# A change to a kernel

A Trainium2 kernel in raw Bass. Each change is traced through the code before it is run; then its result is given, and at the end why.

## The inputs

From the reference program:

~~~python
D_MODEL = 1024
BATCH = 1
SEQ = 256
DEPTH = 2
DEC_BATCH = 8
DEC_SEQ = 8
PAST_LEN = 256
PAGE_SIZE = 128
N_RET_LAYERS = DEPTH // 2
N_MOBA_LAYERS = DEPTH - N_RET_LAYERS
RET_HEADS = 4
RET_DK = D_MODEL // RET_HEADS
RET_DV = 2 * RET_DK
RET_VW = RET_HEADS * RET_DV
RET_CHUNK = 128
ROPE_BASE = 10000.0
MOBA_HEADS = 8
MOBA_HD = D_MODEL // MOBA_HEADS
MOBA_W = MOBA_HEADS * MOBA_HD
MOBA_BLOCK = 256
MOBA_TOPK = 3
MOBA_Q_BLOCK = 64
REL_BUCKETS = 32
REL_MAX_DIST = 128
EPS = 1e-6
kernel_name = "yoco_retention_moba_step"
_drawn_inputs = setup_inputs
def setup_inputs(seed: int = 0) -> dict:
    key = jax.random.key(seed)
    ks = jax.random.split(key, 20)
    n_pages = PAST_LEN // PAGE_SIZE
    n_used = DEC_BATCH * n_pages
    n_phys = n_used + n_used // 4
    def nrm(k, shape, scale):
        return jax.random.normal(k, shape, jnp.float32) * scale
    def gain(k, shape):
        return 1.0 + 0.02 * jax.random.normal(k, shape, jnp.float32)
    ret_in_w = 2 * RET_HEADS * RET_DK + 2 * RET_VW
    return {
        "x_prompt": nrm(ks[0], (BATCH, SEQ, D_MODEL), 1.0),
        "x_sample": nrm(ks[1], (DEC_BATCH, DEC_SEQ, D_MODEL), 1.0),
        "state_ret": nrm(ks[2], (N_RET_LAYERS, DEC_BATCH, RET_HEADS, RET_DK, RET_DV), RET_DK ** -0.5),
        "cache_k": nrm(ks[3], (n_phys, PAGE_SIZE, MOBA_HEADS, MOBA_HD), 1.0),
        "cache_v": nrm(ks[4], (n_phys, PAGE_SIZE, MOBA_HEADS, MOBA_HD), 1.0),
        "page_table": jax.random.permutation(ks[5], n_phys)[:n_used].reshape(DEC_BATCH, n_pages).astype(jnp.int32),
        "ret_norm_w": gain(ks[6], (N_RET_LAYERS, D_MODEL)),
        "ret_w_in": nrm(ks[7], (N_RET_LAYERS, D_MODEL, ret_in_w), D_MODEL ** -0.5),
        "ret_gn_w": gain(ks[8], (N_RET_LAYERS, RET_HEADS, RET_DV)),
        "ret_w_out": nrm(ks[9], (N_RET_LAYERS, RET_VW, D_MODEL), RET_VW ** -0.5),
        "kv_norm_w": gain(ks[10], (D_MODEL,)),
        "w_kv": nrm(ks[11], (D_MODEL, 2 * MOBA_W), D_MODEL ** -0.5),
        "k_norm_w": gain(ks[12], (MOBA_HD,)),
        "moba_norm_w": gain(ks[13], (N_MOBA_LAYERS, D_MODEL)),
        "moba_w_in": nrm(ks[14], (N_MOBA_LAYERS, D_MODEL, 2 * MOBA_W), D_MODEL ** -0.5),
        "q_norm_w": gain(ks[15], (N_MOBA_LAYERS, MOBA_HD)),
        "moba_w_out": nrm(ks[16], (N_MOBA_LAYERS, MOBA_W, D_MODEL), MOBA_W ** -0.5),
        "rel_bias": nrm(ks[17], (REL_BUCKETS, MOBA_HEADS), 0.5),
    }
def setup_inputs(seed=0):
    import zlib
    import numpy as np
    out = dict(_drawn_inputs(seed))
    spreads = {}
    factors = {'ret_gn_w': 5.472,
     'kv_norm_w': 2.907,
     'k_norm_w': 3.073,
     'moba_norm_w': 8.0,
     'q_norm_w': 8.0}
    for name, (base, spread) in spreads.items():
        noise = np.random.default_rng([zlib.crc32(name.encode()), seed]).standard_normal(out[name].shape)
        drawn = base * np.exp(spread * noise) if base else spread * noise
        out[name] = __import__('jax').numpy.asarray(drawn.astype(out[name].dtype))
    for name, factor in factors.items():
        out[name] = (out[name] * factor).astype(out[name].dtype)
    return out
~~~

## The kernel

This version passes the check below. Parts that the changes do not touch are left out, as marked.

~~~python
import math
from contextlib import ExitStack
import numpy as np
import concourse.bass as bass
from concourse import mybir
F32 = mybir.dt.float32
F32R = mybir.dt.float32r
I32 = mybir.dt.int32
ALU = mybir.AluOpType
ACT = mybir.ActivationFunctionType
AX = mybir.AxisListType
P = 128
D = 1024
KT = D // P
TP, TS = 256, 64
T = TP + TS
NSEQ, NEW = 8, 8
RH, DK, DV = 4, 256, 512
MH, HD = 8, 128
PAST, PAGE = 256, 128
NPG = PAST // PAGE
EPS = 1e-6
MASKED = -1e30
BUCKETS, MAX_DIST = 32, 128
CW = 2048
RAW = 3
NST = 8
NCP = 4
FAR = PAST + NEW - 1
LINE = 392
TOK = [(0, P), (P, P), (TP, TS)]
PAIRED = ("rv", "mk", "mv", "mo")
TILES = {"rq": 2, "rk": 2, "rv": 3, "rg": 2, "ro": 2, "mq": 2, "mk": 3, "mv": 3, "mg": 2, "mo": 3}
LOG_DECAY = [math.log1p(-(2.0 ** (-5 - h))) for h in range(RH)]
C_COS, C_SIN = 0, T
C_DS = 2 * T
C_QD = C_DS + RH * TS
C_KDP = C_QD + RH * TS
C_KDS = C_KDP + 2 * RH
C_SEL = C_KDS + RH
C_SB = C_SEL + TS
C_DT = C_SB
C_N = C_DT + RH * TP
def shape_constants():
    half = DK // 2
    inv = np.float32(10000.0) ** (-np.arange(half, dtype=np.float32) / half)
    pos = np.concatenate([np.arange(TP), PAST + np.tile(np.arange(NEW), NSEQ)]).astype(np.float32)
    ang = (pos[None, :] * inv[:, None].astype(np.float32)).astype(np.float32).astype(np.float64)
    lg = np.array(LOG_DECAY)
    scale = DK ** -0.5
# ... lines 51 to 77 left out
def kp_banks(n):
    return (6, 7) if n % 2 else (3, 4)
def sb_bank(pair):
    return (6, 3, 5, 5)[pair]
def tile_order(kind, a, b):
    return (2, 0, 1) if (kind, a, b) == ("mo", 1, 1) else tuple(range(TILES[kind]))
def make_schedule():
    chunks, steps, use, used = [], [], {}, [0] * 8
    def fill(bank, *key):
        use[(*key, bank)] = used[bank]
        used[bank] += 1
    tiles, tile_bank = [0], {}
    def chunk(kind, a, b, gaps):
        c = len(chunks)
        chunks.append((kind, a, b))
        steps.append(("CHUNK", c))
        paired, n = kind in PAIRED, TILES[kind]
        starts = {0: 0} if n == 3 else {0: 0, 1: 2}
        mids = {0: 1, 1: 2, 2: 3} if n == 3 else {0: 1, 1: 3}
        size = KT // 2 if paired else KT
        whole = c + 1 if paired and b == 0 else c
        for i in tile_order(kind, a, b):
            if i in starts:
                steps.append(("WS", c + 1, starts[i]))
            if whole == c and paired:
                at = tile_bank[c, i]
            else:
                at = tile_bank[whole, i] = tiles[0] % 3
                tiles[0] += 1
                fill(at, "TILE", whole, i)
            mid, end = gaps[i] if i < len(gaps) and isinstance(gaps[i], tuple) else ([], gaps[i] if i < len(gaps) else [])
            cut = size // 2 if mid else 0
            if mid:
                steps.append(("MM", c, i, at, 0, cut))
            if i in mids:
                steps.append(("WS", c + 1, mids[i]))
            for s in mid:
                add(*s)
            steps.append(("MM", c, i, at, cut, size))
            if whole == c:
                steps.append(("TILE", c, i, at))
            for s in end:
                add(*s)
        steps.append(("ENDCHUNK", c))
# ... lines 122 to 139 left out
            fill(7, "OSM")
        if s == ("NS", 1):
            fill(5, "NORM", 1)
        if s == ("QS", 0):
            fill(7, "QSS")
        steps.append(s)
    def states(h):
        return [[("XC", h, 0)], [("UP", h, 0)], [("UP", h, 1)], [("XC", h, 1)], [("UP", h, 2)], [("UP", h, 3)],
                [("FX", h), ("GNA", h), ("SG", h)], [("US", h)], [("SS", h)], [("SR", h), ("SM", h)]]
    for kt in range(KT):
        fill(kt, "X", kt)
    steps.append(("X",))
    steps.append(("NORM", 0))
    for h in range(RH):
        u = states(h - 1) if h else [[]] * 10
        chunk("rq", h, 0, u[0:2] if h else [([("RP",)], []), [("ST", 0)]])
        chunk("rk", h, 0, u[2:4] if h else [[("BT",)], []])
        chunk("rv", h, 0, u[4:7])
        chunk("rv", h, 1, u[7:10])
        chunk("rg", h, 0, [[("KT", h)], [("SC", h)] + ([("SH", h - 1)] if h in (1, 2) else [])])
        chunk("rg", h, 1, [[("OP", h)], [("SF", h), ("OSI", h)]])
    def halves(g):
        return [(g[2 * n], g[2 * n + 1]) for n in range(len(g) // 2)]
    g = [[] for _ in range(32)]
    for at, step in ((0, ("XC", 3, 0)), (1, ("SH", 2)), (2, ("XC", 3, 1)), (4, ("FX", 3)), (4, ("GNA", 3)), (5, ("SG", 3)),
                     (6, ("SS", 3)), (8, ("SR", 3)), (9, ("SM", 3)), (11, ("SH", 3)), (13, ("UP", 3, 0)), (16, ("UP", 3, 1)),
                     (19, ("UP", 3, 2)), (22, ("UP", 3, 3)), (24, ("US", 3))):
        g[at].append(step)
    for n in range(KT - 1):
        g[18 + 2 * n] += [("SQ", n), ("W", n)]
        if n % 2:
            g[20 + 2 * n].append(("NS", n))
# ... lines 172 to 174 left out
    for n in range(8):
        chunk("ro", n // 4, n % 4, g[2 * n:2 * n + 2])
    add("W", KT - 1)
    add("SQ", KT - 1)
    mid = [[("NS", KT - 1)]] + [[("ME", n)] + ([("QS", n - 2)] if n >= 2 else []) for n in range(MH - 1)]
    end = [[("RMS",)]] + [[] for _ in range(MH - 1)]
    for kt in range(KT + 1):
        end[1 + (kt + 1) // 2].append(("NB", kt))
    end[6].append(("ST", 1))
    g = [(mid[n], end[n]) for n in range(MH)]
    for c in range(4):
        chunk("mq", c, 0, g[2 * c:2 * c + 2])
    g = [[] for _ in range(30)]
    g[0] += [("ME", 7), ("QS", 5)]
    g[1].append(("QS", 6))
    g[2] += [("QS", 7), ("QR",)]
    for n in range(8):
        at = 2 + 3 * n
        if n:
            g[at] += [("KS", 2 * n - 2), ("KS", 2 * n - 1)]
        if n == 4:
            g[at].append(("SE",))
        g[at] += [("KP", 2 * n), ("KP", 2 * n + 1)]
    g[16].append(("KX", 0))
    g[18].append(("KX", 1))
    g[25] += [("KS", 14), ("KS", 15)]
    g[26].append(("KX", 2))
    g[27].append(("KX", 3))
    g[28] += [("SN",), ("SA", 0), ("SA", 1)]
    g[29] += [("SD", 0), ("SD", 1)]
    g = halves(g)
    for c in range(4):
        chunk("mk", c // 2, c % 2, g[3 * c:3 * c + 3])
    chunk("mv", 0, 0, g[12:15])
    g = [[] for _ in range(34)]
    for n, at in enumerate((6, 6, 9, 9, 12, 12, 15, 15, 21, 21, 24, 24, 27, 27, 30, 30)):
        g[at].append(("PV", n))
    g[0].append(("SB", 0))
    g[1] += [("SB", 1), ("SA", 2)]
    g[2] += [("SA", 3), ("SD", 2)]
    g[3].append(("SD", 3))
# ... lines 216 to 218 left out
        for lag, kind in ((4, "A"), (7, "B"), (9, "C")):
# ... lines 220 to 233 left out
def build(nc, a):
# ... lines 235 to 237 left out
    with ctx:
        def sb(name, shape, dt=F32, stack=ctx):
            return stack.enter_context(nc.sbuf_tensor(name, shape, dt))
        def sem(name):
            return ctx.enter_context(nc.semaphore(name))
# ... lines 243 to 253 left out
        wcols = sb("wcols", [P, 48])
        eps = sb("eps", [P, 2])
        rsb = sb("rsb", [P, T])
        rms = sb("rms", [P, 4])
        pages = sb("pages", [1, NSEQ * NPG], I32)
        W_RET, W_KV, W_MOBA, W_GN, W_Q = 0, 8, 16, 24, 40
        ret = ExitStack()
        def rb(name, shape, dt=F32):
            return sb(name, shape, dt, ret)
        st = rb("st", [P, NST, 2 * DV])
        cst = rb("cst", [P, C_SB])
        dt = rb("dt", [P, TP])
        rin = rb("rin", [P, T])
        raw_qk = rb("raw_qk", [P, 2, 2, T])
# ... lines 268 to 294 left out
        def mb(name, shape, dt=F32):
            return sb(name, shape, dt, moba)
# ... lines 297 to 326 left out
        bank = [ctx.enter_context(nc.psum_tensor(f"bank{i}", [P, 512], F32)) for i in range(8)]
        v_rows = nc.dram_tensor("v_rows", (NSEQ, 4, NEW, DV), F32, kind="Internal").ap()
        k_rows = nc.dram_tensor("k_rows", (NSEQ, 4, NEW, DK), F32, kind="Internal").ap()
        one_line = nc.dram_tensor("bias_line", (MH, LINE), F32, kind="Internal").ap()
        scratch = nc.dram_tensor("bias_lines", (P, MH, LINE), F32, kind="Internal").ap()
        x_loaded = [sem(f"x_loaded{t}") for t in range(3)]
        eye_loaded, wrow_loaded, cst_loaded = sem("eye_loaded"), sem("wrow_loaded"), sem("cst_loaded")
        roots_done, diag_done, wcols_done = sem("roots_done"), sem("diag_done"), sem("wcols_done")
# ... lines 335 to 338 left out
        bank_read = [sem(f"bank_read{i}") for i in range(8)]
# ... lines 340 to 374 left out
            def __init__(self, eng, s):
                self.eng, self.s, self.n = eng, s, 0
            def __call__(self, ins):
                ins.then_inc(self.s, 1)
                self.n += 1
            def wait(self):
                self.eng.wait_ge(self.s, self.n)
        def await_free(pe, b, *key):
            if use[(*key, b)]:
                pe.wait_ge(bank_read[b], use[(*key, b)])
        def await_full(eng, b, *key):
            eng.wait_ge(bank_full[b], use[(*key, b)] + 1)
        def await_read(eng, b, *key):
            eng.wait_ge(bank_read[b], use[(*key, b)] + 1)
        def await_lo(eng, c, n):
            if c == 0 and n >= 2:
                eng.wait_ge(first_lo_done, n - 1)
            else:
                eng.wait_ge(w_lo_done, 4 * c + n + 1 - (2 if c else 0))
        def await_ks(eng, n):
            if n < 0:
                return
            if n % 8 == 7:
                await_full(eng, 5, "PS", n // 8)
            else:
                eng.wait_ge(ks_done, n + 1 - (n + 1) // 8)
        def window(n, bb):
            return wide[:, n, 24 * bb:24 * bb + 32]
        def x_pieces(c):
            return KT // 2 if chunks[c][0] in PAIRED else KT
        hi_parts = [s for s in steps if s[0] in ("YA", "PG")]
        lo_parts = [s for s in steps if s[0] in ("YB", "PG")]
        def y_hi(*step):
            return 3 * KT + hi_parts.index(step) + 1
        def y_lo(*step):
            return 3 * KT + lo_parts.index(step) + 1
        def await_ret_over(eng):
            for s in range(RH * NSEQ - NST, RH * NSEQ):
                eng.wait_ge(st_stored[s % NST], 16 * (s // NST + 1))
            eng.wait_ge(fin_stored, 16 * RH)
            eng.wait_ge(y_lo_done, RH)
        def qz_at(d):
            flat = qz[:, 256 * d:256 * d + 272].rearrange("p (g x) -> p g x", x=136)
            return flat[:, :, 0:P].rearrange("p g (j m) -> p g j m", m=32)[:, :, :, 0:NEW]
        def y_now(h):
            return raw_qk.ap().rearrange("p a e t -> p (a e) t") if h == 2 else scr[:, 0:4, :]
        def y_parts(h):
            k0 = 4 * (h % 2)
            hi, lo = (ym_hi, ym_lo) if h < 2 else (xn_hi, xn_lo)
            return hi[:, k0:k0 + 4, 0:T], lo[:, k0:k0 + 4, :]
        def up_bank(b, d):
            return (6, 7, 3, 4)[2 * (b % 2) + d]
        def tile_use(kind, i):
            c = [k for k, x in enumerate(chunks) if x[0] == kind and (kind not in PAIRED or x[2])][i // TILES[kind]]
            return next((s[3], *s[:3]) for s in steps if s[:3] == ("TILE", c, i % TILES[kind]))
        def await_chunk_used(eng, c):
            if chunks[c][0] in PAIRED and chunks[c][2] == 0:
                eng.wait_ge(pair_half, sum(x[0] in PAIRED and x[2] == 0 for x in chunks[0:c + 1]))
            else:
                await_full(eng, *next((s[3], *s[:3]) for s in steps if s[:3] == ("TILE", c, TILES[chunks[c][0]] - 1)))
# ... lines 435 to 448 left out
        def chunk_view(buf, c, s):
            return buf[:, s, :].rearrange("p (k n) -> p k n", k=x_pieces(c))
# ... lines 451 to 453 left out
        def out_rows(name):
            p, s = a[f"{name}_prompt"], a[f"{name}_sample"]
            if name != "y":
                p, s = p.rearrange("b t h d -> b t (h d)"), s.rearrange("b t h d -> b t (h d)")
            return [p[0, 0:P], p[0, P:TP], s.rearrange("b t d -> (b t) d")]
# ... lines 459 to 461 left out
        def _(sp):
            n_stored = [0]
            skew = MH * LINE - 1
            def store(dst, src):
                sp.dma_start(dst, src).then_inc(stored, 16)
                n_stored[0] += 16
            def load_chunk(c):
                if c >= nchunks:
                    return
                if c >= RAW:
                    await_lo(sp, c - RAW, 1)
                    await_lo(sp, c - RAW, 3)
                to, src = chunk_view(w_raw, c, c % RAW), chunk_source(c)
                if c == 0:
                    sp.dma_start(to[:, 0:KT // 2], src[:, 0:KT // 2]).then_inc(first_w_loaded, 16)
                    to, src = to[:, KT // 2:KT], src[:, KT // 2:KT]
                sp.dma_start(to, src).then_inc(w_loaded[c % RAW], 16)
            def load_state(s):
                if s >= RH * NSEQ:
                    return
                if s >= NST:
                    sp.wait_ge(st_stored[s % NST], 16 * (s // NST))
                elif s < 3:
                    await_full(sp, KT - 1, "X", KT - 1)
                    sp.wait_ge(roots_done, 2)
                sp.dma_start(st[:, s % NST, :].rearrange("p (k e) -> p k e", k=2),
                             st_dram[s % NSEQ, s // NSEQ]).then_inc(st_loaded[s % NST], 16)
            def store_state(s):
                for d in range(2):
                    await_read(sp, up_bank(s, d), "UP", s // NSEQ, s % NSEQ // 2)
                sp.dma_start(st_out[s % NSEQ, s // NSEQ],
                             st[:, s % NST, :].rearrange("p (k e) -> p k e", k=2)).then_inc(st_stored[s % NST], 16)
            def load_pair(pair):
                load_state(2 * pair)
                load_state(2 * pair + 1)
            def store_pair(pair):
                store_state(2 * pair)
                store_state(2 * pair + 1)
            def load_page(n):
                m, vals = n % 16, n >= 16
                if n >= 16 + NCP:
                    sp.wait_ge(pv_done, n - 15 - NCP)
                elif n >= NCP:
                    await_full(sp, kp_banks(n - NCP)[1], "KP", n - NCP)
                page = sp.value_load(pages[0:1, m:m + 1], min_val=0, max_val=a["cache_k"].shape[0] - 1)
                src = a["cache_v"] if vals else a["cache_k"]
                sp.dma_start(cache[:, n % NCP, :], src[bass.ds(page, 1)].rearrange("o p h d -> p (o h d)"))\
                    .then_inc(cache_loaded[n % NCP], 16)
            for t, (c0, m) in enumerate(TOK):
                sp.dma_start(st[0:m, t, :], x_rows[t]).then_inc(x_loaded[t], 16)
                if t == 0:
                    sp.dma_start(eye[:, :], a["c_eye"]).then_inc(eye_loaded, 16)
            sp.wait_ge(x_loaded[1], 16)
            load_chunk(0)
            load_chunk(1)
            sp.dma_start(cst[:, :], a["c_ret"][:, 0:C_SB]).then_inc(cst_loaded, 16)
            sp.dma_start(dt[:, :], a["c_ret"][:, C_DT:C_DT + TP]).then_inc(dt_loaded, 16)
            sp.dma_start(hot[:, :], a["c_hot"]).then_inc(table_loaded, 16)
            sp.dma_start(relb[:, :], a["rel_bias"]).then_inc(table_loaded, 16)
            for step in steps:
                kind = step[0]
                if kind == "CHUNK":
                    c = step[1]
                    load_chunk(c + 2)
                    if c == 3:
                        await_read(sp, 6, "BT")
                        sp.dma_start(one_line, line[:, :]).then_inc(line_stored, 16)
                        sp.dma_start(pages[:, :], a["page_table"].rearrange("b n -> (b n)").rearrange("(o n) -> o n", o=1))\
# ... lines 530 to 608 left out
                elif kind == "KX" and step[1] % 2 == 0:
                    p = step[1] // 2
                    for t, (c0, m) in enumerate(TOK):
                        await_read(sp, *tile_use("mk", 3 * p + t))
                        sp.dma_start(k_out[t][:, 512 * p:512 * p + 512], rows[0:m, t, :]).then_inc(rows_stored, 16)
                elif kind == "SN":
# ... lines 615 to 617 left out
                elif kind == "YA" and step[1] == 0:
                    for t in range(3):
                        await_read(sp, *tile_use("mv", 3 + t))
                    for t, (c0, m) in enumerate(TOK):
                        store(v_out[t], mvp[:, t, :] if t < 2 else mvs[0:TS, :])
                elif kind == "TILE" and chunks[step[1]][0] == "mo":
                    p, t = chunks[step[1]][1], step[2]
                    await_read(sp, *tile_use("mo", 3 * p + t))
                    sp.dma_start(y_out[t][:, 512 * p:512 * p + 512], rows[0:TOK[t][1], t, :]).then_inc(rows_stored, 16)
            for s in range(RH * NSEQ - NST, RH * NSEQ):
# ... lines 628 to 632 left out
        def _(pe):
            def close(mm, b):
                mm.then_inc(bank_full[b], 1)
            def project(step):
# ... lines 637 to 642 left out
                if c == 0:
                    if i == 1:
                        return
                    tiles = [(0, b), (1, tile_use("rq", 1)[0])]
                    await_free(pe, *tile_use("rq", 1))
                if base + k0 == 0:
                    await_free(pe, b, "TILE", whole, i)
# ... lines 650 to 696 left out
            for step in steps:
                kind = step[0]
                if kind == "X":
                    pe.wait_ge(eps_done, 1)
                    for n in range(5):
                        pe.matmul(bank[7][:, 0:TP], qz[:, 0:P], qz[:, 0:TP], start=True, stop=True)
                    pe.wait_ge(eye_loaded, 16)
                    for t, (c0, m) in enumerate(TOK):
                        pe.wait_ge(x_loaded[t], 16)
                        for kt in range(KT):
                            mm = pe.transpose(bank[kt][:, c0:c0 + m], st[0:m, t, P * kt:P * kt + P], ident[0:m, 0:m])
                            if t == 2 and kt == 3:
                                pe.wait_ge(wrow_loaded, 16 * 5)
                                mm = pe.transpose(bank[3][:, 384:425], wrow[:, :], ident[0:41, 0:41])
                            if t == 2 and kt < KT - 1:
                                close(mm, kt)
                    for n in range(4):
                        mm = pe.matmul(bank[7][:, 384:512], qz[:, 0:P], qz[:, 0:P], start=True, stop=True)
                    close(mm, 7)
                elif kind == "RP":
                    pe.wait_ge(diag_done, 1)
                    await_free(pe, 3, *step)
                    for t, (c0, m) in enumerate(TOK):
                        mm = pe.matmul(bank[3][:, c0:c0 + m], ones[0:m, :], diag[0:m, t, 0:m], start=True, stop=True)
                    close(mm, 3)
                elif kind == "NS":
                    kt = step[1]
                    if kt == 1:
                        await_free(pe, 5, "NORM", 1)
                    if kt < KT - 2:
                        pe.wait_ge(pair_sum_done, kt // 2 + 1)
                    else:
# ... lines 729 to 753 left out
                elif kind == "OP":
                    h = step[1]
                    await_read(pe, 5, "SC", h)
                    for i in range(3 * h, 3 * h + 3):
                        await_read(pe, *tile_use("rv", i))
                    for e in range(4):
                        b = 6 + e // 2
# ... lines 761 to 947 left out
        def _(act):
            done = Steps(act, act_steps)
            def lower_half(dst, b):
                act.activation(dst, bank[b][TS:P, :], ACT.Copy).then_inc(half_done, 1)
            def split_hi(c, n):
                if c >= nchunks:
                    return
                if c == 0 and n == 0:
                    act.wait_ge(first_w_loaded, 16)
                elif n == (2 if c == 0 else 0):
                    act.wait_ge(w_loaded[c % RAW], 16 * (c // RAW + 1))
                    if c >= 2:
                        await_chunk_used(act, c - 2)
                part = slice(CW // 4 * n, CW // 4 * (n + 1))
                act.activation(w_hi[:, c % 2, part], w_raw[:, c % RAW, part], ACT.Copy).then_inc(w_hi_done, 1)
            for r0, name, n in ((W_RET, "ret_norm_w", 8), (W_KV, "kv_norm_w", 8), (W_MOBA, "moba_norm_w", 8),
                                (W_GN, "ret_gn_w", 16), (W_Q, "q_norm_w", 1)):
                v = a[name]
                v = {1: lambda: v, 2: lambda: v.rearrange("a n -> (a n)"),
                     3: lambda: v.rearrange("a h n -> (a h n)")}[len(v.shape)]()
                act.dma_start(wrow[r0:r0 + n, :], v.rearrange("(r p) -> r p", p=P)).then_inc(wrow_loaded, 16)
            act.wait_ge(eps_done, 1)
            nk = 0
            for step in steps:
# ... lines 972 to 974 left out
                elif kind == "XC" and step[2] == 1:
                    await_full(act, 5, "UR", step[1])
                    act.activation(cross[:, :], bank[5][:, :], ACT.Copy).then_inc(bank_read[5], 1)
                elif kind == "OSI":
                    await_full(act, 5, *step)
                    act.activation(scr[:, 0:4, TP:T], bank[5][:, 0:4 * TS].rearrange("p (e i) -> p e i", e=4), ACT.Copy)\
                        .then_inc(bank_read[5], 1)
                elif kind == "W":
                    kt = step[1]
                    await_read(act, *tile_use("ro", KT + kt))
                    if kt == 0:
                        await_full(act, *tile_use("ro", KT - 1))
                    act.activation(ym_hi[:, kt, :], xT[:, kt, :], ACT.Copy, scale=wcols[:, W_MOBA + kt:W_MOBA + kt + 1])\
                        .then_inc(x_hi_done, 1)
                elif kind == "SQ":
                    kt = step[1]
                    await_read(act, *tile_use("ro", KT + kt))
                    if kt == 0:
                        act.wait_ge(y_lo_done, RH)
                    act.activation(scr[:, kt, :], xT[:, kt, :], ACT.Square).then_inc(sq_done, 1)
                elif kind == "RMS":
                    await_full(act, 5, "NORM", 1)
                    act.activation(rsb[:, :], bank[5][:, 0:T], ACT.Sqrt, bias=eps[:, 0:1], scale=1.0 / D)\
                        .then_inc(bank_read[5], 1)
                elif kind == "NB":
# ... lines 1000 to 1002 left out
                    if kt == 0:
                        await_full(act, *tile_use("ro", 2 * KT - 1))
                    act.wait_ge(unsplit_done, kt + 1)
                    act.activation(xn_hi[:, kt, 0:T], scr[:, kt, :], ACT.Copy).then_inc(x_hi_done, 1)
                elif kind == "ST":
                    n = step[1]
                    act.wait_ge(x_lo_done, (8, 24, y_lo("PG", 0), y_lo("PG", 1))[n])
                    if n:
                        await_full(act, *tile_use(*(("rv", 11), ("mv", 5), ("mv", 5))[n - 1]))
                    ks_at = slice(0, KT) if n < 2 else slice(4 * n - 8, 4 * n - 4)
                    act.activation(xn_hi[:, ks_at, T:T + TS], xn_lo[:, ks_at, TP:T].bitcast(F32), ACT.Copy).then_inc(stack_done, 1)
                elif kind == "ME":
                    head = step[1]
                    await_read(act, *tile_use("mq", head))
                    if head >= 2:
                        act.wait_ge(qs_done, head - 1)
# ... lines 1019 to 1027 left out
                elif kind == "X":
                    done(act.activation(rms[:, 3:4], eps[:, 0:1], ACT.Sqrt))
                    flat = scr.ap().rearrange("p k t -> p (k t)")
                    for t in range(2):
                        act.wait_ge(x_loaded[t], 16)
                        done(act.activation(flat[:, D * t:D * t + D], st[:, t, :], ACT.Square, accum_out=rms[:, t:t + 1]))
                elif kind == "NORM":
                    def scaled(kt):
                        if kt < 2:
                            await_read(act, kt, "X", kt)
                        else:
                            await_full(act, kt, "X", kt)
                        src = xT[:, kt, :] if kt < 2 else bank[kt][:, 0:T]
                        act.activation(xn_hi[:, kt, 0:T], src, ACT.Copy,
                                       scale=wcols[:, W_RET + kt:W_RET + kt + 1]).then_inc(x_hi_done, 1)
                    def keep(kt):
                        act.wait_ge(x_lo_done, kt + 1)
                        act.activation(xT[:, kt, :], bank[kt][:, 0:T], ACT.Copy).then_inc(bank_read[kt], 1)
                    act.wait_ge(x_loaded[2], 16)
                    flat = raw_qk.ap().rearrange("p a b t -> p (a b t)")
                    done(act.activation(flat[0:TS, 0:D], st[0:TS, 2, :], ACT.Square, accum_out=rms[0:TS, 2:3]))
                    done.wait()
                    act.activation(rms[:, 0:2], rms[:, 0:2], ACT.Sqrt, bias=eps[:, 0:1], scale=1.0 / D).then_inc(roots_done, 1)
                    act.activation(rms[0:TS, 2:3], rms[0:TS, 2:3], ACT.Sqrt, bias=eps[0:TS, 0:1], scale=1.0 / D)\
                        .then_inc(roots_done, 1)
                    act.wait_ge(wcols_done, 1)
                    scaled(0)
                    split_hi(0, 0)
                    scaled(1)
                    scaled(2)
                    split_hi(0, 1)
                    scaled(3)
                    split_hi(0, 2)
                    scaled(4)
                    scaled(5)
                    keep(3)
                    split_hi(0, 3)
                    scaled(6)
                    scaled(7)
                    keep(2)
                    for kt in range(4, KT):
                        keep(kt)
                elif kind == "TILE":
                    c, i, b = step[1:]
                    what, h, part = chunks[c]
                    if what in ("rq", "ro") and i == 1 and (what == "ro" or h) and part == 0 and (what == "rq" or h == 0):
                        last = h - 1 if what == "rq" else RH - 1
                        await_read(act, *tile_use("rg", 4 * last + 3))
                        act.activation(gs[:, 2:4, :], gs[:, 2:4, :], ACT.Silu).then_inc(silu_done, 1)
                    if what in ("ro", "mq"):
                        continue
                    if what == "mo" and i == 1:
                        continue
                    if what == "mg":
                        g = 2 * h + i
# ... lines 1083 to 1085 left out
                        else:
                            act.wait_ge(gate_done, g - 1)
                        act.activation(th[:, g % 2, :], scr[:, g, :], ACT.Tanh, scale=0.5).then_inc(tanh_done, 1)
                        continue
                    if what in ("rq", "rk"):
                        continue
                    if what == "rg":
                        if part == 1 and i == 0:
                            await_read(act, *tile_use("rg", 4 * h + 1))
                            act.activation(gs[:, 0:2, :], gs[:, 0:2, :], ACT.Silu).then_inc(silu_done, 1)
                        continue
                    await_full(act, b, *step[:3])
                    if what == "rv" and i < 2:
                        if h:
                            await_full(act, 4, "SF", h - 1)
                        else:
                            act.wait_ge(diag_done, 1)
                        act.activation(vp[:, i, :], bank[b][:, :], ACT.Copy, scale=rms[:, i:i + 1]).then_inc(bank_read[b], 1)
                    elif what == "rv":
                        if h:
# ... lines 1106 to 1110 left out
                        await_read(act, b, *step[:3])
                        act.activation(vs_hi[:, :], vs[:, :], ACT.Copy, scale=rms[0:TS, 2:3]).then_inc(vs_hi_done, 1)
                    elif what == "mk":
                        m = TOK[i][1]
                        src = bank[b]
                        if i == 2:
# ... lines 1117 to 1121 left out
                            act.wait_ge(sum_done, h + 1)
                        act.activation(key_sq[0:m, :], src[0:m, :], ACT.Square).then_inc(key_sq_done, 1)
                        act.wait_ge(key_sum_done, nk + 1)
                        act.activation(kss[0:m, nk % 2, :], kss[0:m, nk % 2, :], ACT.Sqrt, bias=eps[0:m, 0:1], scale=1.0 / HD)\
                            .then_inc(kss_done, 1)
                        nk += 1
                    elif what == "mv" and i < 2:
                        act.activation(mvp[:, i, 512 * h:512 * h + 512], bank[b][:, :], ACT.Copy).then_inc(bank_read[b], 1)
                    elif what == "mv":
                        lower_half(mvs[0:TS, 512 * h:512 * h + 512], b)
                    elif what == "mo":
                        act.wait_ge(rows_stored, 48 * (2 + h))
                        if i == 0:
                            act.activation(rows[:, i, :], bank[b][:, :], ACT.Copy).then_inc(bank_read[b], 1)
                        else:
                            lower_half(rows[0:TS, i, :], b)
                elif kind == "KT":
# ... lines 1139 to 1152 left out
                    await_read(act, 4, *step)
                    act.activation(ks_hi[:, :], ks[:, :], ACT.Copy).then_inc(ks_hi_done, 1)
                elif kind == "OP":
                    h = step[1]
# ... lines 1157 to 1162 left out
                    for n in range(2):
                        await_full(act, 6 + n, *step)
                        act.activation(scr[:, 2 * n:2 * n + 2, 0:TP], bank[6 + n][:, :].rearrange("p (e i) -> p e i", e=2),
                                       ACT.Copy).then_inc(bank_read[6 + n], 1)
                elif kind == "SF":
                    h = step[1]
# ... lines 1169 to 1173 left out
                elif kind == "GNA":
                    h = step[1]
                    await_read(act, 5, "FX", h)
                    act.activation(scr[:, 4:8, :], scr[:, 0:4, :], ACT.Square).then_inc(sq_done, 1)
                elif kind == "SS":
                    h = step[1]
# ... lines 1180 to 1182 left out
                elif kind == "SH":
                    h = step[1]
                    act.wait_ge(y_done, h + 1)
                    if h == 2:
                        await_full(act, *tile_use("rg", 15))
                    act.activation(y_parts(h)[0], y_now(h), ACT.Copy).then_inc(y_hi_done, 1)
                elif kind == "MB":
                    await_ret_over(act)
                elif kind == "QR":
                    await_full(act, 7, "QSS")
                    act.activation(rsq[:, :], bank[7][:, 0:20], ACT.Sqrt, bias=eps[:, 1:2]).then_inc(bank_read[7], 1)
                elif kind == "KP":
                    n = step[1]
# ... lines 1196 to 1200 left out
                elif kind == "KX":
                    await_full(act, 7, *step)
                    act.activation(mkT[:, 2 * step[1] + 1, :], bank[7][:, 0:T], ACT.Copy).then_inc(bank_read[7], 1)
                elif kind == "SA":
                    p = step[1]
                    act.wait_ge(sa_max, p + 1)
                    act.activation(ps[:, p % 2, :], ps[:, p % 2, :], ACT.Exp, bias=nmxs[:, p:p + 1],
                                   accum_out=dens[:, p:p + 1]).then_inc(sa_exp, 1)
                elif kind == "SB":
                    p = step[1]
# ... lines 1211 to 1216 left out
                    act.activation(spread[:, 8 * (p % 2):8 * (p % 2) + 8, :, :],
                                   bank[b][:, 0:PAST].rearrange("p (n b t) -> p n b t", b=4, t=NEW), ACT.Copy)
                    act.activation(ptn[0:TS, p, :], bank[b][0:TS, PAST:PAST + P], ACT.Copy).then_inc(bank_read[b], 1)
                elif kind == "YC":
                    await_full(act, 7, "OSM")
                    act.activation(ops, bank[7][:, :], ACT.Copy).then_inc(bank_read[7], 1)
                elif kind == "A":
                    h = step[1]
# ... lines 1225 to 1229 left out
                elif kind == "B":
                    h = step[1]
                    await_full(act, 4, *step)
                    if h >= 2:
                        await_full(act, 6, "C", h - 2)
                    act.activation(pt[:, h % 2, :], bank[4][:, 0:TP + P], ACT.Copy).then_inc(bank_read[4], 1)
                elif kind == "C":
                    h = step[1]
                    await_full(act, 6, *step)
                    act.activation(mqT[:, h, 0:TP], bank[6][:, 0:TP], ACT.Copy).then_inc(bank_read[6], 1)
                elif kind == "YA":
                    h = step[1]
                    if h == 0:
                        await_full(act, *tile_use("mv", 5))
                    act.wait_ge(yf_done, h + 1)
                    act.activation(xn_hi[:, h, 0:TP], yf[:, h % 2, :], ACT.Copy).then_inc(x_hi_done, 1)
                elif kind == "PG":
                    hs = slice(4 * step[1], 4 * step[1] + 4)
                    act.wait_ge(yfs_done, step[1] + 1)
                    await_full(act, *tile_use("mv", 5))
                    act.activation(xn_hi[:, hs, TP:T], yfs[:, hs, :], ACT.Copy).then_inc(x_hi_done, 1)
        @block.vector
        def _(dve):
            done = Steps(dve, dve_steps)
            def split_lo(c, n):
                if c >= nchunks:
                    return
                part = slice(CW // 4 * n, CW // 4 * (n + 1))
                dve.wait_ge(w_hi_done, 4 * c + n + 1)
                dve.tensor_tensor(w_lo[:, c % 2, part], w_raw[:, c % RAW, part], w_hi[:, c % 2, part].bitcast(F32),
                                  ALU.subtract).then_inc(w_lo_done, 1)
            def normed(kt, col, src):
                dve.scalar_tensor_tensor(scr[:, kt, :], src, wcols[:, col + kt:col + kt + 1], rsb[:, :],
                                         ALU.mult, ALU.mult).then_inc(unsplit_done, 1)
            def lower(kt):
                dve.wait_ge(x_hi_done, kt + 1)
                dve.tensor_tensor(xn_lo[:, kt, :], scr[:, kt, :], xn_hi[:, kt, 0:T].bitcast(F32), ALU.subtract)\
                    .then_inc(x_lo_done, 1)
            n_half = [0]
            def upper_half(dst, b):
                n_half[0] += 1
                dve.wait_ge(half_done, n_half[0])
                return dve.tensor_tensor(dst, bank[b][0:TS, :], dst, ALU.add)
            nk = 0
            for step in steps:
                kind = step[0]
                if kind == "WS":
                    split_lo(*step[1:])
                elif kind == "X":
                    await_full(dve, 3, "X", 3)
                    dve.tensor_copy(wcols[:, 0:41], bank[3][:, 384:425]).then_inc(wcols_done, 1)
                    dve.wait_ge(wcols_done, 1)
                elif kind == "NORM":
                    def scaled_lo(kt):
                        dve.wait_ge(x_hi_done, kt + 1)
                        src = xT[:, kt, :] if kt < 2 else bank[kt][:, 0:T]
                        dve.scalar_tensor_tensor(xn_lo[:, kt, :], src, wcols[:, W_RET + kt:W_RET + kt + 1],
                                                 xn_hi[:, kt, 0:T].bitcast(F32), ALU.mult, ALU.subtract).then_inc(x_lo_done, 1)
                    for kt in range(2):
                        await_full(dve, kt, "X", kt)
                        dve.tensor_copy(xT[:, kt, :], bank[kt][:, 0:T]).then_inc(bank_read[kt], 1)
                    dve.wait_ge(roots_done, 2)
                    done(dve.reciprocal(rms[:, 0:2], rms[:, 0:2]))
                    done(dve.reciprocal(rms[0:TS, 2:3], rms[0:TS, 2:3]))
                    for kt in range(2):
                        await_read(dve, kt, "X", kt)
                    scaled_lo(0)
                    split_lo(0, 0)
                    scaled_lo(1)
                    done.wait()
                    dve.wait_ge(eye_loaded, 16)
                    for t, (c0, m) in enumerate(TOK):
                        ins = dve.tensor_scalar(diag[0:m, t, 0:m], ident[0:m, 0:m], rms[0:m, t:t + 1], None, ALU.mult)
                    ins.then_inc(diag_done, 1)
                    scaled_lo(2)
                    split_lo(0, 1)
                    for kt in range(3, KT):
                        scaled_lo(kt)
                elif kind == "RP":
                    await_full(dve, 3, *step)
                    dve.tensor_copy(rin[:, :], bank[3][:, 0:T]).then_inc(bank_read[3], 1)
                    await_read(dve, 3, *step)
                elif kind == "W":
                    kt = step[1]
                    dve.wait_ge(x_hi_done, KT + kt + 1)
                    dve.scalar_tensor_tensor(ym_lo[:, kt, :], xT[:, kt, :], wcols[:, W_MOBA + kt:W_MOBA + kt + 1],
                                             ym_hi[:, kt, :].bitcast(F32), ALU.mult, ALU.subtract).then_inc(x_lo_done, 1)
                elif kind == "RMS":
                    await_read(dve, 5, "NORM", 1)
                    done(dve.reciprocal(rsb[:, :], rsb[:, :]))
                    done.wait()
                elif kind == "NB":
                    kt = step[1]
                    if kt < KT:
                        normed(kt, W_KV, xT[:, kt, :])
                    if kt:
                        dve.wait_ge(x_hi_done, 2 * KT + kt)
                        dve.tensor_tensor(xn_lo[:, kt - 1, :], scr[:, kt - 1, :], xn_hi[:, kt - 1, 0:T].bitcast(F32),
                                          ALU.subtract).then_inc(x_lo_done, 1)
                elif kind == "ME":
                    head = step[1]
                    b = tile_use("mq", head)[0]
                    await_full(dve, *tile_use("mq", head))
                    if head >= 2:
                        dve.wait_ge(q_done, head - 1)
                    dve.tensor_tensor(ps[:, head % 2, :], bank[b][:, 0:T], rsb[:, :], ALU.mult).then_inc(bank_read[b], 1)
                elif kind == "TILE":
                    c, i, b = step[1:]
                    what, h, part = chunks[c]
                    if what == "ro":
                        n = 2 * part + i
                        await_full(dve, b, *step[:3])
                        if h:
                            await_read(dve, *tile_use("ro", n))
                        dve.tensor_tensor(xT[:, n, :], xT[:, n, :], bank[b][:, 0:T], ALU.add).then_inc(bank_read[b], 1)
                    elif what in ("rq", "rk"):
                        qk = int(what == "rk")
                        await_full(dve, b, *step[:3])
                        if h:
                            dve.wait_ge(rot_done, 2 * h - 1 + qk)
                        dve.tensor_tensor(raw_qk[:, qk, i, :], bank[b][:, 0:T], rin[:, :], ALU.mult).then_inc(bank_read[b], 1)
                    elif what == "rg":
                        await_full(dve, b, *step[:3])
                        if h == 0:
                            dve.wait_ge(line_stored, 16)
                        else:
                            dve.wait_ge(gated_done, h)
                        dve.tensor_tensor(gs[:, 2 * part + i, :], bank[b][:, 0:T], rin[:, :], ALU.mult).then_inc(bank_read[b], 1)
                    elif what == "rv" and i == 2:
                        upper_half(vs[:, :], b).then_inc(bank_read[b], 1)
                    elif what == "mv" and i == 2:
                        upper_half(mvs[0:TS, 512 * h:512 * h + 512], b).then_inc(bank_read[b], 1)
                    elif what == "mg":
                        await_full(dve, b, *step[:3])
                        dve.tensor_tensor(scr[:, 2 * h + i, :], bank[b][:, 0:T], rsb[:, :], ALU.mult).then_inc(bank_read[b], 1)
                    elif what == "mk":
                        m = TOK[i][1]
# ... lines 1367 to 1373 left out
                        if nk >= 2:
                            await_read(dve, *tile_use("mk", nk - 2))
                        dve.tensor_reduce(kss[0:m, nk % 2, :], key_sq[0:m, :].rearrange("p (h d) -> p h d", d=HD), AX.X, ALU.add)\
                            .then_inc(key_sum_done, 1)
                        dve.wait_ge(kss_done, nk + 1)
                        done(dve.reciprocal(kss[0:m, nk % 2, :], kss[0:m, nk % 2, :]))
                        done.wait()
                        if h:
                            dve.wait_ge(rows_stored, 48)
# ... lines 1383 to 1394 left out
                elif kind == "SC":
# ... lines 1396 to 1405 left out
                    dve.scalar_tensor_tensor(s2[:, :], bank[5][0:TS, TP + P:TP + P + TS], rms[0:TS, 2:3],
                                             cst[0:TS, C_DS + TS * h:C_DS + TS * h + TS], ALU.mult, ALU.mult).then_inc(bank_read[5], 1)
                elif kind == "UP":
                    h, pair = step[1:]
                    for q in range(4):
# ... lines 1411 to 1413 left out
                        dve.scalar_tensor_tensor(state, state, math.exp(NEW * LOG_DECAY[h]), bank[up_bank(b, d)][:, :],
                                                 ALU.mult, ALU.add).then_inc(bank_read[up_bank(b, d)], 1)
                elif kind == "FX":
                    await_full(dve, 5, *step)
# ... lines 1418 to 1420 left out
                elif kind == "SR":
                    await_read(dve, 5, "SS", step[1])
                    done(dve.reciprocal(rsb[:, :], rsb[:, :]))
                    done.wait()
                elif kind == "GNA":
                    dve.wait_ge(sq_done, step[1] + 1)
                    done(dve.tensor_tensor(scr[:, 4:6, :], scr[:, 4:6, :], scr[:, 6:8, :], ALU.add))
                    done.wait()
                    dve.tensor_tensor(scr[:, 4, :], scr[:, 4, :], scr[:, 5, :], ALU.add).then_inc(sq_sum_done, 1)
                elif kind == "SG":
# ... lines 1431 to 1633 left out
_OUTS = [("y_prompt", (1, TP, D)), ("y_sample", (NSEQ, NEW, D)),
# ... lines 1635 to 1637 left out
def kernel(**inputs):
# ... lines 1639 to 1644 left out
    for name, v in given.items():
        arrays[f"in_{name}"] = v
        aps[name] = nc.dram_tensor(f"in_{name}", v.shape, mybir.dt.from_np(v.dtype), kind="ExternalInput").ap()
    for name, shape in _OUTS:
        aps[name] = nc.dram_tensor(f"out_{name}", shape, F32, kind="ExternalOutput").ap()
# ... lines 1650 to 1653 left out
~~~

## The check

Each version is built for the chip and then run in the instruction-level simulator with its race detector on. The run must end, and the outputs must be finite and agree with the reference within bounds. A version can fail by a data race, a semaphore race, a deadlock, NaN or inf, wrong values, a read of memory that it has not written, or a refusal by the build. The simulator fills memory that was never written with NaN and refuses most reads of bytes that still belong to an earlier tile. The race detector takes semaphore waits and drains, with what follows from them, as order. Queue order serves between TensorE's matmuls and transposes, except in the row-tile case below; on another engine it does not order a compute instruction's write after an earlier compute instruction's read, whatever the distance. It also counts as data races, when nothing orders them, two engines on one PSUM bank and 32-partition quadrant, reads included; two matmuls from different row tiles of one tiling mode into one bank and quadrant; and two Pool instructions in which different Q7 cores both read or both write the same 16 partitions, the cores being counted from each operand's start partition. A wait on an engine's compute instruction covers its earlier compute instructions. Most reads of SBUF or PSUM bytes last written under another tensor's name are refused, padding included.

## Change 1, to the kernel above

~~~diff
--- before.py
+++ after.py
@@ -152,8 +152,8 @@
     steps.append(("NORM", 0))
     for h in range(RH):
         u = states(h - 1) if h else [[]] * 10
-        chunk("rq", h, 0, u[0:2] if h else [([("RP",)], []), [("ST", 0)]])
-        chunk("rk", h, 0, u[2:4] if h else [[("BT",)], []])
+        chunk("rq", h, 0, u[0:2] if h else [[], [("ST", 0)]])
+        chunk("rk", h, 0, u[2:4] if h else [([("RP",)], [("BT",)]), []])
         chunk("rv", h, 0, u[4:7])
         chunk("rv", h, 1, u[7:10])
         chunk("rg", h, 0, [[("KT", h)], [("SC", h)] + ([("SH", h - 1)] if h in (1, 2) else [])])
@@ -197,7 +197,7 @@
         g[at] += [("KP", 2 * n), ("KP", 2 * n + 1)]
     g[16].append(("KX", 0))
     g[18].append(("KX", 1))
-    g[25] += [("KS", 14), ("KS", 15)]
+    g[26] += [("KS", 14), ("KS", 15)]
     g[26].append(("KX", 2))
     g[27].append(("KX", 3))
     g[28] += [("SN",), ("SA", 0), ("SA", 1)]
@@ -511,7 +511,7 @@
                 sp.dma_start(st[0:m, t, :], x_rows[t]).then_inc(x_loaded[t], 16)
                 if t == 0:
                     sp.dma_start(eye[:, :], a["c_eye"]).then_inc(eye_loaded, 16)
-            sp.wait_ge(x_loaded[1], 16)
+            sp.wait_ge(wrow_loaded, 16 * 5)
             load_chunk(0)
             load_chunk(1)
             sp.dma_start(cst[:, :], a["c_ret"][:, 0:C_SB]).then_inc(cst_loaded, 16)
@@ -710,7 +710,7 @@
                                 mm = pe.transpose(bank[3][:, 384:425], wrow[:, :], ident[0:41, 0:41])
                             if t == 2 and kt < KT - 1:
                                 close(mm, kt)
-                    for n in range(4):
+                    for n in range(7):
                         mm = pe.matmul(bank[7][:, 384:512], qz[:, 0:P], qz[:, 0:P], start=True, stop=True)
                     close(mm, 7)
                 elif kind == "RP":
@@ -1043,13 +1043,8 @@
                     def keep(kt):
                         act.wait_ge(x_lo_done, kt + 1)
                         act.activation(xT[:, kt, :], bank[kt][:, 0:T], ACT.Copy).then_inc(bank_read[kt], 1)
-                    act.wait_ge(x_loaded[2], 16)
-                    flat = raw_qk.ap().rearrange("p a b t -> p (a b t)")
-                    done(act.activation(flat[0:TS, 0:D], st[0:TS, 2, :], ACT.Square, accum_out=rms[0:TS, 2:3]))
-                    done.wait()
-                    act.activation(rms[:, 0:2], rms[:, 0:2], ACT.Sqrt, bias=eps[:, 0:1], scale=1.0 / D).then_inc(roots_done, 1)
-                    act.activation(rms[0:TS, 2:3], rms[0:TS, 2:3], ACT.Sqrt, bias=eps[0:TS, 0:1], scale=1.0 / D)\
-                        .then_inc(roots_done, 1)
+                    await_full(act, 3, "X", 3)
+                    act.activation(wcols[:, 0:41], bank[3][:, 384:425], ACT.Copy).then_inc(wcols_done, 1)
                     act.wait_ge(wcols_done, 1)
                     scaled(0)
                     split_hi(0, 0)
@@ -1064,6 +1059,13 @@
                     split_hi(0, 3)
                     scaled(6)
                     scaled(7)
+                    act.wait_ge(x_loaded[2], 16)
+                    flat = raw_qk.ap().rearrange("p a b t -> p (a b t)")
+                    done(act.activation(flat[0:TS, 0:D], st[0:TS, 2, :], ACT.Square, accum_out=rms[0:TS, 2:3]))
+                    done.wait()
+                    act.activation(rms[:, 0:2], rms[:, 0:2], ACT.Sqrt, bias=eps[:, 0:1], scale=1.0 / D).then_inc(roots_done, 1)
+                    act.activation(rms[0:TS, 2:3], rms[0:TS, 2:3], ACT.Sqrt, bias=eps[0:TS, 0:1], scale=1.0 / D)\
+                        .then_inc(roots_done, 1)
                     keep(2)
                     for kt in range(4, KT):
                         keep(kt)
@@ -1275,10 +1277,6 @@
                 kind = step[0]
                 if kind == "WS":
                     split_lo(*step[1:])
-                elif kind == "X":
-                    await_full(dve, 3, "X", 3)
-                    dve.tensor_copy(wcols[:, 0:41], bank[3][:, 384:425]).then_inc(wcols_done, 1)
-                    dve.wait_ge(wcols_done, 1)
                 elif kind == "NORM":
                     def scaled_lo(kt):
                         dve.wait_ge(x_hi_done, kt + 1)
@@ -1288,27 +1286,32 @@
                     for kt in range(2):
                         await_full(dve, kt, "X", kt)
                         dve.tensor_copy(xT[:, kt, :], bank[kt][:, 0:T]).then_inc(bank_read[kt], 1)
+                    for kt in range(2):
+                        await_read(dve, kt, "X", kt)
+                    dve.wait_ge(wcols_done, 1)
+                    scaled_lo(0)
+                    split_lo(0, 0)
+                    scaled_lo(1)
+                    scaled_lo(2)
+                    split_lo(0, 1)
+                    for kt in range(3, KT):
+                        scaled_lo(kt)
                     dve.wait_ge(roots_done, 2)
                     done(dve.reciprocal(rms[:, 0:2], rms[:, 0:2]))
                     done(dve.reciprocal(rms[0:TS, 2:3], rms[0:TS, 2:3]))
-                    for kt in range(2):
-                        await_read(dve, kt, "X", kt)
-                    scaled_lo(0)
-                    split_lo(0, 0)
-                    scaled_lo(1)
                     done.wait()
                     dve.wait_ge(eye_loaded, 16)
                     for t, (c0, m) in enumerate(TOK):
                         ins = dve.tensor_scalar(diag[0:m, t, 0:m], ident[0:m, 0:m], rms[0:m, t:t + 1], None, ALU.mult)
                     ins.then_inc(diag_done, 1)
-                    scaled_lo(2)
-                    split_lo(0, 1)
-                    for kt in range(3, KT):
-                        scaled_lo(kt)
                 elif kind == "RP":
                     await_full(dve, 3, *step)
                     dve.tensor_copy(rin[:, :], bank[3][:, 0:T]).then_inc(bank_read[3], 1)
                     await_read(dve, 3, *step)
+                    for i in range(2):
+                        b = tile_use("rq", i)[0]
+                        await_full(dve, *tile_use("rq", i))
+                        dve.tensor_tensor(raw_qk[:, 0, i, :], bank[b][:, 0:T], rin[:, :], ALU.mult).then_inc(bank_read[b], 1)
                 elif kind == "W":
                     kt = step[1]
                     dve.wait_ge(x_hi_done, KT + kt + 1)
@@ -1344,6 +1347,8 @@
                         dve.tensor_tensor(xT[:, n, :], xT[:, n, :], bank[b][:, 0:T], ALU.add).then_inc(bank_read[b], 1)
                     elif what in ("rq", "rk"):
                         qk = int(what == "rk")
+                        if h == 0 and qk == 0:
+                            continue
                         await_full(dve, b, *step[:3])
                         if h:
                             dve.wait_ge(rot_done, 2 * h - 1 + qk)
~~~

### Trace

1. Hunks in order.
- `make_schedule`, h=0: RP leaves chunk rq tile 0 and becomes the mid step of rk tile 0; BT stays its end step. Banks 0, 1, 2, 3, 6.
- `g[25]` to `g[26]`: KS 14 and 15 move half a tile later, in the mv chunk. Bank 5, `ks_done`.
- SP: `x_loaded[1]` wait replaced by `wrow_loaded` 80.
- PE X: 4 warm matmuls into bank 7 become 7.
- ACT NORM: token-2 square and both square roots go after `scaled(7)`; ACT now copies `wcols` from bank 3. `raw_qk`, `rms`, `roots_done`, `wcols_done`.
- DVE: X branch removed; `scaled_lo` and `split_lo` now precede the reciprocals and `diag`.
- DVE RP: multiplies rq tiles 0 and 1 into `raw_qk[:, 0, i, :]`.
- DVE TILE: rq of h=0 skipped.

2. New step list. `chunk("rq",0,0)` has n=2: WS(1,0), MM(0,0,bank 0,0,8), WS(1,1), TILE(0,0), WS(1,2), MM(0,1,bank 1,0,8), WS(1,3), TILE(0,1), ST 0. With an empty mid, `cut = 0`, so tile 0 has one MM over 0..8 where two pieces stood. Then rk: WS(2,0), MM(1,0,bank 2,0,4), WS(2,1), RP, MM(1,0,bank 2,4,8), TILE, BT, WS(2,2), MM(1,1,bank 0,0,8), WS(2,3), TILE. `tiles[0] % 3` gives those banks. BT stays after TILE(1,0), and still follows RP. ST moves ahead of RP; on ACT it waits only for `x_lo_done` 8 when n=0, and all eight `scaled_lo` are in NORM.

3. `project` is partly left out. Its printed part handles chunk 0 by doing both tiles at i=0 and returning at i=1; the range 0..8 covers the same pieces as 0..4 and 4..8. Splitting a non-paired chunk at 4 is also done for mq, so rk takes an existing form.

4. SP: can the new `wrow_loaded` wait block? ACT issues five DMAs, each +16, before `act.wait_ge(eps_done, 1)`, giving 80 with no dependence on SP. What the old wait ordered: the loads after it write `w_raw`, `cst`, `dt`, `hot` and `relb`, none of which is the x data. The x buffers in `st` slots 0..2 are overwritten only after `await_full(sp, KT - 1, "X", KT - 1)` and `roots_done` 2, both kept.

5. PE X: does the longer warm loop change a count? `close(mm, 7)` is outside the loop, so `bank_full[7]` still gains one. Matmuls complete in issue order by the Trainium skill's TensorE page, so that increment also covers the transposes into bank 7. Columns 384:512 lie in the bank; `qz` was already an operand.

6. `wcols` on ACT. The writer of bank 3 columns 384:425 is the transpose with t=2, kt=3, and `close(mm, kt)` is attached to it. `await_full(act, 3, "X", 3)` is `bank_full[3] >= 1`, after all bank 3 X writes. ACT Copy PSUM to SBUF of [128,41] fp32 is legal. ACT then does `act.wait_ge(wcols_done, 1)` before `scaled(0)`, so the scale operand is not read stale. DVE gets its own `wait_ge(wcols_done, 1)` before `scaled_lo(0)`. One increment in all, as the DVE branch is gone.

7. Is bank 3 overwritten too early, since the ACT read has no `bank_read` increment? RP writes it after `await_free(pe, 3, ...)`, which needs `bank_read[3] >= 1`, posted by `keep(3)`, a later ACT instruction. A wait on it covers the earlier read. Does DVE read bank 3 together with ACT? `scaled_lo(3)` waits `x_hi_done` 4, after `scaled(3)`, and `keep(3)` waits `x_lo_done` 4. No collision.

8. Deadlock in NORM. DVE: copies of banks 0 and 1, `wcols_done`, `scaled_lo(0)` (x_hi 1), `split_lo(0,0)` (w_hi 1), `scaled_lo(1)`, `scaled_lo(2)`, `split_lo(0,1)` (w_hi 2), `scaled_lo(3..7)`, then `roots_done` 2. ACT: `scaled(0)`, split 0, `scaled(1)`, `scaled(2)`, split 1, `scaled(3)`, split 2, `scaled(4)`, `scaled(5)`, `keep(3)`. At `keep(3)` DVE needs x_hi 4 and w_hi 2, both posted. After `scaled(7)` x_hi is 8, so DVE can finish `scaled_lo(7)` without the roots. ACT then posts roots 1 and 2 needing only x loads, and `keep(2)`, `keep(4..7)` have their x_lo. Split 0 uses `first_w_loaded`, splits 2 and 3 `w_loaded[0]`, both issued by SP before its step loop. SP's possible stop at `roots_done` holds no cycle.

9. Moved square: `flat[0:TS, 0:D]` covers 1024 of `raw_qk`'s 1280 columns per partition. Who writes there next? DVE in RP, and it has waited `roots_done` 2, which ACT posts after `done.wait()` on the square. The three accumulators in `rms` are also covered by that wait. The reciprocals follow `roots_done`; `done.wait()` stands before `diag`; `diag_done` comes last. PE's RP waits `diag_done`, and ACT's first `vp` scale waits it too. No access to `rms` lost its wait.

10. RP on DVE: `rin` is written, `await_read(dve, 3, ...)` waits for that copy, then for i=0 `await_full` of bank 0 use 1, and for i=1 bank 1 use 1. `tile_use("rq", i)` selects chunk 0 and TILE(0,i), so keys match the fills. Operands are [128,320] each, one from PSUM. Each posts one `bank_read`, replacing the skipped TILE increments exactly; for h≥1 the `continue` does not apply.

11. Does RP now sit behind something that needs it? DVE reaches RP after WS(1,0..3), WS(2,0), WS(2,1). WS(2,0) needs ACT's `split_hi(2,0)`, which calls `await_chunk_used(act, 0)`: fullness of rq tile 1. PE fills banks 0 and 1 from chunk 0 after X reads (`bank_read` ≥ 1 from DVE's copies), with x_lo of NORM, the first two w_lo pieces of NORM and `first_lo_done` for the other two; none waits for RP. Chunk 1's first half uses bank 2, freed by `keep(2)`, and w_lo from WS(1,*), earlier on DVE. PE RP needs `diag_done` and `keep(3)`. Then rk tile 1 into bank 0 needs `bank_read[0] >= 2`, posted by DVE RP, before which PE has already run RP. The chain runs forward. The `bank_read` increments of DVE RP, one on each bank, order the DVE reads of banks 0 and 1 against PE reuse.

12. Consumers of `raw_qk` for head 0 are in left-out lines; the `bank_read` increments they could wait on are now posted from RP, with the same numbers, after the same kind of write. A consumer at TILE(0,1) would wait longer, but RP needs ACT, DVE, PE and chunk 0's `first_lo_done`, which belongs to chunk 0 and precedes that step.

13. KS move. `halves(g)` pairs 24/25, 26/27, 28/29; `mv` takes the three pairs. KS 14 and 15 go from the end of tile 0 to mid tile 1, behind MM(c,1) first half and its WS. KP 14 and 15 are at g[23], earlier. The `+=` runs before `append(("KX", 2))`, so g[26] is KS 14, KS 15, KX 2; SN stays at 28. Can a wait between need KS 14? The mv tile uses banks 0..2 and weight pieces, while the fullness of bank 5 "PS" 1 serves steps after KP 15. SP's pages 16..19 wait for KP 12..15 full, not KS. Relative order with KX, SN and the bank 5 and 7 fills is kept; `add` itself is partly left out.

14. Weighing. No printed line yields a race, a cycle or an unwritten read. The riskiest new access is DVE's RP multiply of banks 0 and 1 into the `raw_qk` bytes last used by ACT's square; it is closed by `dve.wait_ge(roots_done, 2)`, `await_full(dve, *tile_use("rq", i))` and the `bank_read[b]` increments that PE awaits before reuse. The remaining doubt is in unprinted consumers and `project`. The forecast is a pass.

Verdict before the run: it passes the check (chance of passing: 85 in 100).

### Result

The version passed the check. It also gave the right result on a Trainium2 chip.

## Why change 1 passed

A near version read memory that it had not written, or went out of bounds:

~~~text
RuntimeError: Attempt to read data for sbuf tensor rin (id: 24) accessed memory that's uninitialized
~~~

From that version to this one:

~~~diff
--- before.py
+++ after.py
@@ -188,5 +188,5 @@
     g[0] += [("ME", 7), ("QS", 5)]
     g[1].append(("QS", 6))
-    g[3] += [("QS", 7), ("QR",)]
+    g[2] += [("QS", 7), ("QR",)]
     for n in range(8):
         at = 2 + 3 * n
@@ -1309,4 +1309,8 @@
                     dve.tensor_copy(rin[:, :], bank[3][:, 0:T]).then_inc(bank_read[3], 1)
                     await_read(dve, 3, *step)
+                    for i in range(2):
+                        b = tile_use("rq", i)[0]
+                        await_full(dve, *tile_use("rq", i))
+                        dve.tensor_tensor(raw_qk[:, 0, i, :], bank[b][:, 0:T], rin[:, :], ALU.mult).then_inc(bank_read[b], 1)
                 elif kind == "W":
                     kt = step[1]
@@ -1344,4 +1348,6 @@
                     elif what in ("rq", "rk"):
                         qk = int(what == "rk")
+                        if h == 0 and qk == 0:
+                            continue
                         await_full(dve, b, *step[:3])
                         if h:
~~~

The change puts RP, the only printed step that writes `rin`, into rk tile 0 of head 0. DVE walks `steps` in order, so TILE(0,0) and TILE(0,1) of rq now come before RP. An rq multiply left in the TILE branch would read `rin` before anything wrote it.

That is the near version, whose lines differ by lacking the loop in RP and `if h == 0 and qk == 0:` with its `continue`, and by placing QS 7 and QR in `g[3]`, within the first mk chunk, long after head 0's rq and RP. Its message names `rin` as uninitialized. The message names no instruction, but the head-0 rq multiply in TILE is the first printed read of `rin`, and of the lines that differ only those of this multiply touch `rin`.

In this version the loop sits after `dve.tensor_copy(rin[:, :], bank[3][:, 0:T])` and `await_read(dve, 3, *step)`, which makes DVE wait for its own copy. The Trainium skill's VectorE page says same-engine order alone does not make such a read safe. The loop waits for rq tiles 0 and 1 by `await_full` and posts one `bank_read` on banks 0 and 1. The `continue` prevents both the early read and a second increment.

PE refills bank 0 for rk tile 1 at `bank_read[0] >= 2`, after its own RP matmuls, so no cycle forms. The deciding rule, that a read needs an earlier write, comes from the check and the message. In the kernel before the change, RP stood before TILE(0,0).

The trace in hindsight. The forecast was right. Step 10 decided it: copy of `rin`, `await_read`, two multiplies, and `bank_read` counts that replace the skipped ones. Step 9 also showed that `roots_done` 2 protects `raw_qk`.

Step 2 is false: "WS(1,0), MM(0,0,bank 0,0,8), WS(1,1)". With an empty mid, `if i in mids` appends WS before the only MM, giving WS(1,0), WS(1,1), MM(0,0); likewise WS(1,2), WS(1,3), MM(0,1) and, for rk, WS(2,2), WS(2,3), MM(1,1). The conclusions stand, since those WS entries still precede the same TILE.

Steps 3, 12 and 13 rested partly on left-out lines of `project`, the head-0 consumers and `add`; the pass settles these doubts for the simulator, and the separate chip run gave the right result.

To carry over. When a step that writes a shared operand is moved later in a schedule, list every reader of that operand between the old and new place. Check that each reader moves behind the write with its waits, and that its semaphore increments are neither lost nor doubled.
